# A change to a kernel

A Trainium2 kernel in raw Bass. Each change is traced through the code before it is run; then its result is given, and at the end why.

## The inputs

From the reference program:

~~~python
D_MODEL = 1024
BATCH = 1
SEQ = 2048
DEPTH = 1
DEC_BATCH = 8
DEC_SEQ = 16
PAST_LEN = 4096
CHUNK = 64
POOL_WINDOWS = (2, 4, 8, 16)
POOL_PAST = max(POOL_WINDOWS) - 1
POOL_WIDTH = D_MODEL // 4
POOL_GROUP = POOL_WIDTH // len(POOL_WINDOWS)
CONV_WIDTH = 3 * D_MODEL // 8
CONV_K = 31
SCONV_WIDTH = D_MODEL - POOL_WIDTH - CONV_WIDTH
SCONV_K = 3
MIX_WIDTH = POOL_WIDTH + CONV_WIDTH + SCONV_WIDTH
IN_WIDTH = POOL_WIDTH + 2 * CONV_WIDTH + 3 * SCONV_WIDTH
D_FF = -(-8 * D_MODEL // (3 * 256)) * 256
EPS = 1e-6
kernel_name = 'hybrid_pool_conv_streaming_step'
_drawn_inputs = setup_inputs
def setup_inputs(seed: int = 0) -> dict:
    key = jax.random.key(seed)
    ks = jax.random.split(key, 25)
    f32 = jnp.float32
    def nrm(k, shape, s):
        return jax.random.normal(k, shape, f32) * s
    D = D_MODEL
    return {
        'x_prompt': nrm(ks[0], (BATCH, SEQ, D), 1.0),
        'x_sample': nrm(ks[1], (DEC_BATCH, DEC_SEQ, D), 1.0),
        'c_prompt': nrm(ks[2], (BATCH, D), 1.0),
        'c_sample': nrm(ks[3], (DEC_BATCH, D), 1.0),
        'state_pool': nrm(ks[4], (DEPTH, DEC_BATCH, POOL_PAST, POOL_WIDTH), 1.0),
        'state_conv': nrm(ks[5], (DEPTH, DEC_BATCH, CONV_K - 1, CONV_WIDTH), 0.5),
        'state_sconv': nrm(ks[6], (DEPTH, DEC_BATCH, SCONV_K - 1, SCONV_WIDTH), 1.0),
        'w_ada': nrm(ks[7], (DEPTH, D, 6 * D), 0.5 * D ** -0.5),
        'b_ada': nrm(ks[8], (DEPTH, 6 * D), 0.02),
        'g_pre_mix': 1.0 + nrm(ks[9], (DEPTH, D), 0.05),
        'g_post_mix': 1.0 + nrm(ks[10], (DEPTH, D), 0.05),
        'g_pre_ffn': 1.0 + nrm(ks[11], (DEPTH, D), 0.05),
        'g_post_ffn': 1.0 + nrm(ks[12], (DEPTH, D), 0.05),
        'w_in': nrm(ks[13], (DEPTH, D, IN_WIDTH), D ** -0.5),
        'w_pool': nrm(ks[14], (DEPTH, len(POOL_WINDOWS), POOL_GROUP, POOL_GROUP), POOL_GROUP ** -0.5),
        's_pool': 1.0 + nrm(ks[15], (DEPTH, POOL_WIDTH), 0.05),
        'w_dw': nrm(ks[16], (DEPTH, CONV_K, CONV_WIDTH), CONV_K ** -0.5),
        'b_dw': nrm(ks[17], (DEPTH, CONV_WIDTH), 0.02),
        'ln_g': 1.0 + nrm(ks[18], (DEPTH, CONV_WIDTH), 0.05),
        'ln_b': nrm(ks[19], (DEPTH, CONV_WIDTH), 0.02),
        'w_sc': nrm(ks[20], (DEPTH, SCONV_K, SCONV_WIDTH), SCONV_K ** -0.5),
        'w_out': nrm(ks[21], (DEPTH, MIX_WIDTH, D), MIX_WIDTH ** -0.5),
        'w_gate': nrm(ks[22], (DEPTH, D, D_FF), D ** -0.5),
        'w_up': nrm(ks[23], (DEPTH, D, D_FF), D ** -0.5),
        'w_down': nrm(ks[24], (DEPTH, D_FF, D), D_FF ** -0.5),
    }
def setup_inputs(seed=0):
    import zlib
    import numpy as np
    out = dict(_drawn_inputs(seed))
    spreads = {}
    factors = {'g_post_mix': 3.474,
     'g_pre_ffn': 2.9,
     'g_post_ffn': 4.042,
     's_pool': 7.748,
     'b_dw': 8.0,
     'ln_g': 7.315,
     'ln_b': 37.401}
    for name, (base, spread) in spreads.items():
        noise = np.random.default_rng([zlib.crc32(name.encode()), seed]).standard_normal(out[name].shape)
        drawn = base * np.exp(spread * noise) if base else spread * noise
        out[name] = __import__('jax').numpy.asarray(drawn.astype(out[name].dtype))
    for name, factor in factors.items():
        out[name] = (out[name] * factor).astype(out[name].dtype)
    return out
~~~

## The kernel

This version passes the check below. Parts that the changes do not touch are left out, as marked.

~~~python
from contextlib import ExitStack
import concourse.bass as bass
from concourse import mybir
F32 = mybir.dt.float32
F32R = mybir.dt.float32r
BF16 = mybir.dt.bfloat16
ALU = mybir.AluOpType
ACT = mybir.ActivationFunctionType
P = 128
D = 1024
KD = D // P
T_SAMPLE, T_PROMPT = 128, 2048
SEQS, STEPS = 8, 16
TILES = (T_SAMPLE + T_PROMPT) // P
TB = 4
NT = [2, 3, 4, 4, 4]
NB = len(NT)
T0 = [sum(NT[:b]) for b in range(NB)]
assert sum(NT) == TILES
N = TB * P
RUNS = NT[0] * P // STEPS
EPS = 1e-6
ALIGN, OPERAND = 64, 1024
ROWS = 1 + SEQS
C_PAD, STRIPS = 32, 4
BIAS = C_PAD * (STRIPS - 1) + ROWS
MOD_K = BIAS + 1
WINDOWS = (2, 4, 8, 16)
PAST = max(WINDOWS) - 1
NPOOL, NCONV, NSC = 2, 3, 3
TAPS, STAPS = 31, 3
HIST, SHIST = TAPS - 1, STAPS - 1
NMIX = NPOOL + NCONV + NSC
FF = 2816
WSUM = N + 16
NF = FF // P
PAIRS = NF // 2
HALF = N // 2
KH = KD // 2
PRODUCTS = [("A11", "11", "A"), ("S2", "T2", "B"), ("S1", "T1", "C"), ("S3", "T3", "B"),
            ("A12", "21", "A"), ("S4", "22", "C"), ("A22", "T4", "B")]
NPROD = len(PRODUCTS)
QUARTERS = ["A11", "A12", "A21", "A22"]
SUMS = ["S2", "S4", "S3", "S1"]
# ... lines 45 to 56 stand in the diff
ORDER = [("a", 0), ("g", 0), ("a", 1), ("g", 1), ("a", 2), ("g", 2), ("h", 0), ("c", 0), ("b", 0),
         ("h", 1), ("c", 1), ("b", 1), ("h", 2), ("c", 2), ("b", 2), ("x", 0), ("x", 1)]
NIN = len(ORDER)
SLOT = {"a": 0, "g": 3, "h": 6, "c": 9, "b": 12}
COL0 = {"x": 0, "a": 256, "g": 640, "h": 1024, "b": 1408, "c": 1792}
Y = [("h", 0), ("g", 0), ("g", 1), ("h", 1), ("h", 2), ("a", 0), ("a", 1), ("a", 2)]
Y_ROW = {"g": 0, "a": NPOOL, "h": NPOOL + NCONV}
HIGH = {("h", 0): ("c", 0), ("h", 1): ("c", 1), ("h", 2): ("c", 2),
        ("a", 0): ("b", 1), ("a", 1): ("b", 2), ("a", 2): ("b", 0)}
NY1 = NPOOL + NSC
RING = 5
G_RING = 3
G_LAND = 4
LEAD = 3
EARLY = 6
PRE = 2 * KD
GROUPS = PRE // STRIPS
PART_READ = {part: GROUPS + 1 + n for n, part in enumerate((3, 4, 2, 5))}
PART_ROW = (0, 1, 2, 0, 1, 0)
FOURS = [6, 7, 8, 9, 4, 5, 10, 11]
FOUR_IN = {4: 0, 9: 1, 14: 2}
FOUR_BETWEEN = {1: 3, 6: 4}
FOUR_EARLY = {0: 5, 1: 6, 2: 7}
STREAM = [("in", 0, j_) for j_ in range(NIN)]
STREAM += [("in", 1, j_) for j_ in range(EARLY)]
for c_ in range(NB):
    STREAM += [("out", c_, k_) for k_ in range(NMIX)]
    if c_ + 1 < NB:
        STREAM += [("in", c_ + 1, j_) for j_ in range(0 if c_ else EARLY, NIN)]
    if c_:
        STREAM += [("dn", c_ - 1, k_) for k_ in range(NF)]
    if sliced(c_):
        STREAM += [("sg", c_, p_, i_) for p_ in range(PAIRS) for i_ in range(NPROD)]
    else:
        STREAM += [("gu", c_, m_, i_) for m_ in range(NF) for i_ in range(2)]
STREAM += [("dn", NB - 1, k_) for k_ in range(NF)]
TOTAL = len(STREAM)
PARTS0, PARTS1 = 4, RING
H_SLOTS = 14
PRE_PLACE, PRE_END = [H_SLOTS, 8, H_SLOTS + 4, H_SLOTS + 8], H_SLOTS + 12
def group_under(n):
    return max(g + 1 for g in range(GROUPS) if PRE_PLACE[g] <= H_SLOTS + n < PRE_PLACE[g] + STRIPS)
WARM = (10, 2, 1)
def whole(n):
    return n < PARTS0 or PARTS1 <= n < NIN
def splits(n):
    return sum(not whole(i) for i in range(n + 1))
UNIT = {key: n for n, key in enumerate(STREAM)}
# ... lines 105 to 118 left out
NORMS = [("M", 0), ("M", 1), ("F", 0)]
# ... lines 120 to 122 left out
        NORMS.append(("M", c_ + 1))
    NORMS.append(("F", c_))
    RES += [("mix", c_), ("ffn", c_ - 1)]
RES.append(("ffn", NB - 1))
CHUNKS_AFTER = {0: [0, 1], 1: [2], 2: [3], 3: [4], 4: [5], 5: [6], 6: [7]}
STATS_AT = [14, 14, 6, 6]
VAR_BEHIND = [4, 4, 2, 2]
ROW_AT = [17, 16, 8]
IN_FIRST, IN_BETWEEN, IN_EARLY, IN_OUT = 7, 1, 10, 2
IN_PROJ = [None, (6, 4), (3, 5), (3, 5), (3, 5)]
IN_DOWN = [None, 1, 2, 3]
IN_GATE_UP = [6, 4, 1, 1]
HEAD = 8
F_AFTER = {12: (0, 1), 13: (2, 3), 14: (4, 5), 15: (6, 7)}
ADA_PAIR = (0, 1, 0, 0, 1, 1)
C_ID, C_EPS, C_NHALF = 0, P, P + TB
C_END = C_NHALF + TB
E_ONES, E_CNT = 0, P
E_FOLD = E_CNT + NPOOL * PAST
E_END = E_FOLD + ROWS
Q_G1, Q_G2, Q_SP, Q_WDW, Q_BDW, Q_LG, Q_LB, Q_WSC = 0, 8, 16, 18, 18 + 93, 114, 117, 120
Q_END = Q_WSC + 9
class Steps:
    def __init__(self, sem):
        self.sem, self.n = sem, 0
    def step(self, instruction):
        instruction.then_inc(self.sem, 1)
        self.n += 1
        return self.n
def norm(kind, b):
    return NORMS.index((kind, b))
def tiles_before_norm(q):
    return sum(NT[b] for _, b in NORMS[:q])
def by_channel(q):
    return NORMS[q][0] == "M" and NORMS[q][1] >= 2
def loads_before_norm(q):
    return sum(NT[b] for kind, b in NORMS[:q] if kind == "M" and b < 2)
def turned(q):
    return NORMS[q][0] == "F" and NORMS[q][1] >= 1
def normalised(q):
    return sum(not by_channel(i) for i in range(q))
# ... lines 164 to 171 stand in the diff
MOD_AT = ({0: (0, 1), 1: (2, 3), 2: (4, 5), 3: (6, 7)}, {12: (0, 1, 2), 13: (3, 4, 5), 14: (6, 7)})
HIGH_AT = ({4: ("11",), 5: ("21",), 6: ("22",), 9: ("T1",), 10: ("T3",), 11: ("T2",), 13: ("T4",)},
           {14: ("11",), 15: ("21", "22"), 17: ("T1",), 18: ("T3",), 19: ("T2",), 20: ("T4",)})
LOW_AT = ({5: ("11", "+T1"), 6: ("21", "+T3"), 7: ("22", "+T2"), 8: ("+T4",), 10: ("T1",), 11: ("T3",), 12: ("T2",), 14: ("T4",)},
          {15: ("11", "+T1"), 16: ("21", "+T3", "22", "+T2"), 17: ("+T4",), 18: ("T1",), 19: ("T3",), 20: ("T2",), 21: ("T4",)})
TERMS = {"T1": ("12", "11"), "T3": ("22", "12"), "T2": ("22", "T1"), "T4": ("21", "T2")}
SUM_ORDER = ["T1", "T3", "T2", "T4"]
def by_combos(q):
    return NORMS[q][0] == "F" and sliced(NORMS[q][1])
def combos_before(q):
    return sum(by_combos(i) for i in range(q))
def h_before(q):
    return KD * sum(not by_combos(i) for i in range(q))
def pair_at(b, p):
    return PAIRS * sum(sliced(i) for i in range(b)) + p
def g_store(b, i):
    slot, n = 0, 0
    slots = 2 if sliced(b) else G_LAND
    for b_ in range(b + 1):
        for i_ in range(PAIRS if sliced(b_) else NF):
            if (b_, i_) > (b, i):
                break
            n += i_ % (2 if sliced(b_) else G_LAND) == i % slots
    return i % slots, 16 * n
def turns(q):
    return sum(turned(i) for i in range(q))
def turned_tiles(q):
    return sum(NT[NORMS[i][1]] for i in range(q) if turned(i))
def tiles_before_res(r):
    return sum(NT[b] for _, b in RES[:r])
def tile_order(r):
    kind, b = RES[r]
    return {2: [0, 1], 3: [1, 0, 2] if kind == "ffn" else [0, 1, 2], 4: [0, 3, 1, 2] if kind == "ffn" else [0, 1, 2, 3]}[NT[b]]
BY_TILE = [r for r in range(len(RES)) if sliced(RES[r][1])]
def tile_ends(r, i):
    return (TB - 1) * BY_TILE.index(r) + i + 1
def res_tile(r, t):
    return tiles_before_res(r) + tile_order(r).index(t) + 1
def res_all(r):
    return tiles_before_res(r + 1)
def evac_count(b, j):
    return NIN * b + j + 1
# ... lines 214 to 217 left out
def build(nc, x_all, x_cols, c_all, consts, consts_a, cols, gpost, b_ada, w_ada, w_mix, w_pool, w_gu, w_dn,
# ... lines 219 to 221 left out
    with ctx:
# ... lines 223 to 264 left out
        xt = sb("xt", [P, TB, D])
# ... lines 266 to 354 left out
        turn_landed = sem("turn_landed")
# ... lines 356 to 390 left out
        sums_stored = sem("sums_stored")
# ... lines 392 to 468 left out
        def in_bank(b, j):
            if b == 1 and j == NIN - 1:
# ... lines 471 to 482 left out
                return x_chunk(k)
            return h_f[:, k % 2, :]
        def turned_chunk(q, k):
            return xt[:, 0:NT[NORMS[q][1]], k * P:(k + 1) * P]
        def by_tile(ap):
            return ap.rearrange("p (t m) -> p t m", m=P)
        def x_chunk(k):
            return xt[:, :, :].rearrange("p t d -> p (t d)").rearrange("p (k n) -> p k n", k=KD)[:, k, :]
        def norm_row(b):
            return ps[:, stat_bank(b - 1, 2), 0:N]
        def gu_bank(m, i):
            return (6 if m % 2 else 0) + i
        block = ctx.enter_context(nc.Block())
        @block.sync
        def _(sp):
            def source(n):
                key = STREAM[n]
                if key[0] == "in":
                    return w_mix[key[2]]
                if key[0] == "out" and Y[key[2]][0] == "g":
                    return w_fold[Y[key[2]][1]]
                if key[0] == "out":
                    return w_mix[NIN + key[2]]
                if key[0] == "gu":
                    return w_gu[2 * key[2] + key[3]]
                if key[0] == "sg":
                    part = PRODUCTS[key[3]][0]
                    return w_sums[key[2], SUMS.index(part)] if part in SUMS else w_quarter[key[2], QUARTERS.index(part)]
                return w_dn[key[2]]
            def load(*key):
                n = UNIT[key]
                if n >= RING:
                    sp.wait_ge(w_used, last_in_slot(n) + 1 if n != WIDER + RING else n - RING + 1)
                    if n == WIDER + RING:
                        sp.wait_ge(z_ready, NCONV * 2)
                        sp.wait_ge(states_stored, 48)
                else:
                    sp.wait_ge(pre_used, group_under(n))
                if key[0] == "out" and key[1] == 0 and Y[key[2]][0] == "g":
                    p = Y[key[2]][1]
# ... lines 523 to 530 stand in the diff
            def load_quarters(p):
                if p:
                    sp.wait_ge(sums_stored, 16 * p)
                else:
                    sp.wait_ge(h_lo_ready, h_before(norm("F", 0)))
                    sp.wait_ge(fold_stored[0], 16)
                    sp.wait_ge(fold_stored[1], 16)
                sp.dma_start(s_stage[:, :, :], w_quarter[p].rearrange("q p d -> p q d")).then_inc(quarters_landed, 16)
            def load_g(b, k):
                at, w = NF * b + k, NT[b] * P
                if k == 0:
                    for i in range(2 if sliced(b) else G_LAND):
                        n = (PAIRS if sliced(b) else NF) - 1 - i
                        if b < NB - 1:
                            sp.wait_ge(g_stored[g_store(b, n)[0]], g_store(b, n)[1])
                    if b != NB - 2:
                        sp.wait_ge(turn_landed, 16 * STRIPS * STRIPS * turns(norm("F", min(b + 1, NB - 1)) + 1))
                if b == NB - 1 and k % 2 == 0:
                    sp.wait_ge(g_stored[g_store(b, k // 2)[0]], g_store(b, k // 2)[1])
                if at >= G_LAND:
                    sp.wait_ge(g_lo_ready, at - G_LAND + 1)
                sp.dma_start(down_rings(b)[0][:, at % G_LAND, 0:w], g_mem[b % 2, k, :, 0:w]).then_inc(gf_landed[at % G_LAND], 16)
            def load_x(b):
                for t in range(NT[b]):
                    sp.dma_start(xt[:, t, :], x_v[:, T0[b] + t, :]).then_inc(x_landed, 16)
            def load_res(src, b):
                for t in range(NT[b]):
                    sp.dma_start(xr[:, t, :], src[:, T0[b] + t, :]).then_inc(res_landed, 16)
            def store(dst, kind, b):
                sp.wait_ge(res_tiles, res_all(RES.index((kind, b))))
                sp.dma_start(dst[:, T0[b]:T0[b] + NT[b], :], xr[:, 0:NT[b], :]).then_inc(stored, 16)
            def wait_stored(kind, b):
                sp.wait_ge(stored, 16 * (RES.index((kind, b)) + 1))
            sp.dma_start(c_sb[:, :, :], c_all).then_inc(c_landed, 16)
            load_x(0)
            sp.dma_start(con[:, :], consts).then_inc(ident_landed, 16)
            sp.dma_start(col[:, :], cols).then_inc(const_landed, 16)
            for i in range(STRIPS):
                sp.dma_start(pre[:, PRE_PLACE[i // STRIPS] + i % STRIPS, :], w_ada[i]).then_inc(pre_landed[0], 16)
            sp.dma_start(mod[BIAS:MOD_K, :, :], b_ada[:, 0:3]).then_inc(bias_landed[0], 16)
            sp.dma_start(con_a[:, :], consts_a).then_inc(const_landed, 16)
            for i in range(STRIPS, PRE):
                if i == PRE - STRIPS:
                    for j in range(PARTS0):
                        load("in", 0, j)
                sp.dma_start(pre[:, PRE_PLACE[i // STRIPS] + i % STRIPS, :], w_ada[i]).then_inc(pre_landed[i // STRIPS], 16)
            def load_four(f):
                if f >= 2:
                    sp.wait_ge(four_used, f - 1)
                for i in range(STRIPS):
                    sp.dma_start(four_place(f, i), w_ada[STRIPS * FOURS[f] + i]).then_inc(four_landed[f], 16)
            for j in range(PARTS0, NIN):
# ... lines 583 to 601 left out
                if j == 13:
                    for p in range(NPOOL):
                        sp.dma_start(fold[:, p, :], w_mix[NIN + Y.index(("g", p))]).then_inc(fold_landed, 16)
# ... lines 605 to 618 left out
            def turn_back(b, pieces):
                q, n = norm("F", b), NT[b]
                if 0 in pieces:
                    sp.wait_ge(turn_full, turned_tiles(q + 1))
                for i in pieces:
                    a, s = divmod(i, STRIPS)
                    src = strips(turn_of(b)[:, 0:n, :].rearrange("p t (k m) -> p (t k) m", k=KD), a)[:, :, C_PAD * s:C_PAD * (s + 1)]
                    dst = strips(xt[:, 0:n, :].rearrange("p t (k m) -> p (t k) m", k=KD), s)[:, :, C_PAD * a:C_PAD * (a + 1)]
                    sp.dma_start(dst, src).then_inc(turn_landed, 16)
# ... lines 628 to 632 left out
                sp.dma_start((gate1, gate2)[i][:, :], gates[i, 0:1, :].to_broadcast([P, D])).then_inc(gate_landed[i], 16)
                for q in range(SEQS):
                    sp.dma_start((gate1_first, gate2_first)[i][q * STEPS:(q + 1) * STEPS, :],
                                 gates[i, q + 1:q + 2, :].to_broadcast([STEPS, D])).then_inc(gate_landed[i], 16)
            def store_states(last):
                b = NB - 1 if last else 0
                sp.wait_ge(z_ready, NCONV * (b + 1))
                sp.wait_ge(pooled_ready, NPOOL * (b + 1))
                sp.wait_ge(yc_ready, NSC * (b + 1))
                n = NT[b] * P
                for src, dst in (((xa[:, :, n:n + PAST], o_pool_p), (u[:, :, n:n + HIST], o_conv_p),
                                  (su[:, :, n:n + SHIST], o_sconv_p)) if last else
                                 ((xa_s[:, :, :, :], o_pool_s), (u_s[:, :, 0:SEQS, :], o_conv_s),
                                  (su_s[:, :, 0:SEQS, :], o_sconv_s))):
                    sp.dma_start(dst, src).then_inc(states_stored, 16)
            for c in range(NB):
                for k in range(NMIX):
                    load("out", c, k)
                    if c == 0 and k == 1:
                        sp.wait_ge(four_used, len(FOURS))
                        for i, dst in enumerate((gate1, gate2)):
                            sp.dma_start(dst[0:ROWS, :], gpost[i:i + 1, :].to_broadcast([ROWS, D])).then_inc(gpost_landed, 16)
                        load_res(x_v, 0)
                    if c == 0 and k == NMIX - 2:
                        store_gate(0)
                if c + 1 < NB:
                    for j in range(0 if c else EARLY, NIN):
                        load("in", c + 1, j)
                        if c == 0 and j == EARLY:
                            load_gate(0)
                        if c == 0 and j == NIN - 3:
                            store_gate(1)
                        if c == 0 and j == NIN - 1:
                            load_gate(1)
                        if c == 0 and j == EARLY + 2:
                            store_states(False)
                        if j == 12:
                            store(x1_v, "mix", c)
                        if j == 15 and c:
                            wait_stored("mix", c)
                            sp.wait_ge(xn_ready, normalised(norm("F", c) + 1))
                            load_res(x1_v, c - 1)
                        if c:
                            turn_back(c, turn_pieces(c, j))
                if c:
                    for k in range(NF):
                        load("dn", c - 1, k)
                        load_g(c - 1, k)
                        if c == NB - 1 and k == 11:
                            store(x1_v, "mix", c)
                        if c == NB - 1 and k == 14:
                            wait_stored("mix", c)
                            sp.wait_ge(xn_ready, normalised(norm("F", c) + 1))
                            load_res(x1_v, c - 1)
                        if c == NB - 1:
                            turn_back(c, turn_pieces(c, k))
                for m in range(PAIRS if sliced(c) else NF):
                    if sliced(c):
                        for i in range(NPROD):
                            load("sg", c, m, i)
                    else:
                        load("gu", c, m, 0)
                        load("gu", c, m, 1)
                    if m == (2 if sliced(c) else 4) and c + 2 < NB:
                        if by_combos(norm("F", c)):
                            sp.wait_ge(c_lo_ready, NPROD * (combos_before(norm("F", c)) + 1))
                        elif turned(norm("F", c)):
                            sp.wait_ge(h_lo_ready, h_before(norm("F", c) + 1))
                        else:
                            sp.wait_ge(t_full, KD * transposed(norm("F", c) + 1))
                            sp.wait_ge(states_stored, 16 * 3)
                        if c:
                            sp.wait_ge(res_tiles, res_all(RES.index(("ffn", c - 1))))
                        sp.dma_start(xt[:, :, :].rearrange("p t d -> p (t d)"), x_cols[c]).then_inc(cols_landed, 16)
                    if m == (3 if sliced(c) else 7) and c:
                        store(y_v, "ffn", c - 1)
                    if m == (4 if sliced(c) else 9):
                        if c:
                            wait_stored("ffn", c - 1)
                        else:
                            wait_stored("mix", 0)
                            sp.wait_ge(xn_ready, normalised(norm("F", 0) + 1))
                        if c + 2 < NB:
                            for t in range(NT[c + 2]):
                                sp.dma_start(xr[:, t, :], x_v[:, T0[c + 2] + t, :]).then_inc(sq_landed, 16)
                        else:
                            load_res(*((x_v, c + 1) if c + 1 < NB else (x1_v, c)))
                    if m == (8 if sliced(c) else 17) and c + 2 < NB:
                        sp.wait_ge(x_ssq, tiles_before_norm(norm("M", c + 2) + 1))
                        load_res(x_v, c + 1)
                    if m == (8 if sliced(c) else 15) and c == NB - 2:
                        store_states(True)
            for k in range(NF):
                load("dn", NB - 1, k)
                load_g(NB - 1, k)
            r = RES.index(("ffn", NB - 1))
            for t in tile_order(r)[:-1]:
                sp.wait_ge(res_tiles, res_tile(r, t))
# ... lines 731 to 739 left out
        def _(pe):
# ... lines 741 to 744 left out
            def ada_group(g):
                if g >= 2:
                    pe.wait_ge(ada_read, g - 1)
                pe.wait_ge(pre_landed[g], 16 * STRIPS)
                for k in range(KD):
                    strip = C_PAD * (k % STRIPS)
                    out = ps[strip:strip + C_PAD, ada_bank(g), :].rearrange("p (a n) -> p a n", a=STRIPS)
                    last = nc.tensor.matmul(out, c_s[:, k, :], pre[:, PRE_PLACE[g]:PRE_PLACE[g] + STRIPS, k * P:(k + 1) * P],
                                            start=k < STRIPS, stop=k >= STRIPS, tile_position=(0, strip),
                                            skip_group_check=True)
                last.then_inc(pre_used, 1)
            def ada_units(f):
                q = FOURS[f]
                g, k0 = STRIPS * q // KD, STRIPS * q % KD
# ... lines 759 to 762 left out
                pe.wait_ge(four_landed[f], 16 * STRIPS)
                for h in range(2):
                    for i in range(STRIPS):
                        strip = C_PAD * i
                        last = nc.tensor.matmul(ps[strip:strip + C_PAD, 2 + 2 * ADA_PAIR[g] + h, :], c_s[:, k0 + i, :],
                                                four_place(f, i)[:, 512 * h:512 * h + 512], start=k0 == 0,
                                                stop=k0 + STRIPS == KD, tile_position=(0, strip), skip_group_check=True)
# ... lines 770 to 845 left out
            def project(b, j):
# ... lines 847 to 861 left out
                by_columns(n, ps[:, in_bank(b, j), 0:w], q, w, j == (PARTS0 if b == 0 else 0), b == 1 and j == NIN - 1)
            def by_rows(r, tiles, units, before=None):
                for t in tiles:
                    for n, high, low, first, end, parts, count in units:
                        c, bank = slice(t * P, (t + 1) * P), sum_bank(r, t)
                        if first and before is not None:
# ... lines 868 to 871 left out
                        for st, mv, one, two in ((high, high_of(n), first, False), (high, low_of(n), False, False),
# ... lines 873 to 880 left out
            def mix_out(c, k):
                n, r = UNIT["out", c, k], RES.index(("mix", c))
                def before(t):
# ... lines 884 to 888 left out
                    elif sliced(c - 1):
                        last = pair_at(c - 1, PAIRS - 1) + 1
# ... lines 891 to 910 left out
            def down(b, ks):
                r, units = RES.index(("ffn", b)), []
                rings = down_rings(b)
                for k in ks:
                    at = NF * b + k
                    units.append((UNIT["dn", b, k], rings[1][:, at % G_RING, :], rings[2][:, at % G_RING, :], k == 0, k == NF - 1,
                                  g_lo_ready, at + 1))
                def before(t):
                    bank = sum_bank(r, t)
                    if b == NB - 1:
                        last = pair_at(b, PAIRS - 1) + 1
# ... lines 922 to 930 left out
                    else:
                        pe.wait_ge(mix_read, res_all(r - 1))
                        if bank == 0:
                            pe.wait_ge(evac_done, evac_count(b + 2, NIN - 1))
# ... lines 935 to 938 left out
            def product(b, p, i):
                n, at = UNIT["sg", b, p, i], pair_at(b, p)
                combo_at, f = COMBOS.index(PRODUCTS[i][1]), norm("F", b)
                for g in range(2):
                    if p == 0 and i < 3 and g == 0:
# ... lines 944 to 948 left out
                        if not sliced(b - 1) and bank == 0:
                            pe.wait_ge(evac_done, evac_count(b + 1, NIN - 1))
# ... lines 951 to 975 left out
            def gate_up(b, m):
                q, w = norm("F", b), NT[b] * P
                for i in range(2):
                    n = UNIT["gu", b, m, i]
                    if m >= 2:
                        pe.wait_ge(g_ready if i else silu_ready, ff_count(b, m - 2))
                    elif m == 0 and b == 0:
                        pe.wait_ge(evac_done, evac_count(1, NIN - 2))
                    elif m == 0 and b + 1 < NB:
                        pe.wait_ge(evac_done, evac_count(b + 1, NIN - 2 + i))
# ... lines 986 to 1045 left out
            for j in range(PARTS0, NIN):
# ... lines 1047 to 1052 left out
            pe.wait_ge(evac_done, evac_count(0, NIN - 1))
# ... lines 1054 to 1072 left out
            for c in range(NB):
                for k in range(NMIX):
                    mix_out(c, k)
                if c + 1 < NB:
                    for j in range(0 if c else EARLY, NIN):
# ... lines 1078 to 1081 left out
                        if c == 0:
                            for ch in F_AFTER.get(j, ()):
# ... lines 1084 to 1087 left out
                for m in range(PAIRS if sliced(c) else NF):
# ... lines 1089 to 1105 left out
        def _(act):
# ... lines 1107 to 1110 left out
            def ahead(*key):
                n = UNIT[key] + LEAD
# ... lines 1113 to 1142 left out
            def mix_squares(kind, b):
# ... lines 1144 to 1146 left out
                for i, t in enumerate(tile_order(r)):
                    if r in BY_TILE and i < NT[b] - 1:
                        act.wait_ge(tile_done, tile_ends(r, i))
                    else:
                        act.wait_ge(w_used, UNIT[("out", b, NMIX - 1) if kind == "mix" else ("dn", b, NF - 1)] + 1)
# ... lines 1152 to 1155 left out
            def modulate(q, k):
# ... lines 1157 to 1165 left out
                elif turned(q):
                    act.wait_ge(turn_landed, 16 * STRIPS * STRIPS * turns(q + 1))
# ... lines 1168 to 1181 left out
            def h_split(q, k):
                w = NT[NORMS[q][1]] * P
                act.wait_ge(t_read, KD * q + k + 1)
                if by_channel(q) and k == 0:
                    b = NORMS[q][1]
                    act.wait_ge(w_used, UNIT[("sg", b - 2, PAIRS - 1, NPROD - 1) if sliced(b - 2) else ("gu", b - 2, NF - 1, 1)] + 1)
                if q == norm("F", 0):
                    act.wait_ge(*((h_free, k + 1) if k < KD - 1 else (w_used, UNIT["in", 1, NIN - 1] + 1)))
                if turned(q):
                    b = NORMS[q][1]
                    act.wait_ge(w_used, UNIT["in", b + 1, NIN - 1] + 1)
# ... lines 1193 to 1263 left out
            def hidden_high(b, k):
# ... lines 1265 to 1267 left out
                if at >= G_RING:
                    b0, k0 = divmod(at - G_RING, NF)
                    act.wait_ge(w_used, UNIT["dn", b0, k0] + 1)
                nc.scalar.activation(g_hi[:, at % G_RING, 0:w], gf[:, at % G_LAND, 0:w], ACT.Copy).then_inc(g_hi_ready, 1)
            def store_sums(key):
                if key in SUMS_KEPT_AT:
                    p = SUMS_KEPT_AT[key]
                    act.wait_ge(sums_made, p + 1)
                    nc.scalar.dma_start(w_sums[p].rearrange("q p d -> p q d"), s_stage[:, :, :]).then_inc(sums_stored, 16)
# ... lines 1277 to 1285 left out
            def combo_high(q, name):
                b, first = NORMS[q][1], NPROD * combos_before(q)
                if name == "11":
                    act.wait_ge(t_read, KD * (q + 1))
                    act.wait_ge(w_used, UNIT[("in", b + 1, NIN - 1) if b + 1 < NB else ("sg", b - 1, PAIRS - 1, NPROD - 1)] + 1)
                    if b == SUMMED + 1:
                        act.wait_ge(sums_stored, 16 * PAIRS)
# ... lines 1293 to 1295 left out
            def first_copies(b, p):
                n, at = UNIT["sg", b, p, 0], pair_at(b, p)
# ... lines 1298 to 1351 left out
            for j in range(NIN):
# ... lines 1353 to 1376 left out
            spread_ones()
            ada_out(FOURS[7] // 2)
            mean_out(0)
            for i in range(NY1):
                y_split(0, i)
            centred_squares(0)
            ahead("in", 1, 3)
            evacuate(1, 3)
            var_out(0)
            ahead("in", 1, 4)
            evacuate(1, 4)
            conformer_out(0)
            ahead("in", 1, 5)
            evacuate(1, 5)
            for c in range(NB):
                for k in range(NMIX):
                    ahead("out", c, k)
                    store_sums(("out", c, k))
                    if k == 0 and c:
                        if sliced(c - 1):
                            store_pair(c - 1, PAIRS - 1)
                        else:
                            store_chunk(c - 1, NF - 1)
                    if 0 < c < NB - 1:
                        for ch in CHUNKS_AFTER.get(k, []):
                            modulate(norm("M", c + 1), ch)
                            h_split(norm("M", c + 1), ch)
                    elif c and k >= NMIX - G_RING:
                        hidden_high(c - 1, k - (NMIX - G_RING))
                if c + 1 < NB:
                    j0 = 0 if c else EARLY
                    for j in range(j0, NIN):
                        if j == j0:
                            mix_squares("mix", c)
                        ahead("in", c + 1, j)
                        store_sums(("in", c + 1, j))
                        if c == 0 and j == NIN - 1:
                            for ch in range(KD):
                                h_split(norm("F", 0), ch)
                        evacuate(c + 1, j)
# ... lines 1417 to 1426 stand in the diff
                            hidden_high(c - 1, j - (NIN - 2))
                if c:
                    if c + 1 == NB:
                        mix_squares("mix", c)
                    for k in range(NF):
                        ahead("dn", c - 1, k)
                        store_sums(("dn", c - 1, k))
                        if k + 2 < NF and (k or c < NB - 1):
                            hidden_high(c - 1, k + 2)
                        if c + 1 == NB and k == 4:
                            for i, t in enumerate(tile_order(RES.index(("mix", c)))):
                                x_square(norm("F", c), t, i)
                        if c + 1 == NB and k == 6:
                            for t in range(NT[c]):
                                x_normalise(norm("F", c), t)
                        if sliced(c):
                            for ch in MOD_AT[c == NB - 1].get(k, ()):
                                modulate(norm("F", c), ch)
                            for name in HIGH_AT[c == NB - 1].get(k, ()):
                                combo_high(norm("F", c), name)
                        else:
                            for ch in f_chunks(c, k):
                                modulate(norm("F", c), ch)
                                h_split(norm("F", c), ch)
                if c:
                    mix_squares("ffn", c - 1)
                for m in range(PAIRS if sliced(c) else NF):
                    for i in range(NPROD if sliced(c) else 0):
                        ahead("sg", c, m, i)
                        if i == 0:
                            if m:
                                silu_21(c, m - 1)
                            first_copies(c, m)
                        elif i == 2 and m:
                            store_pair(c, m - 1)
                        elif i == 4:
                            silu_22(c, m)
                            silu_11(c, m)
                        elif i == 6:
                            silu_12(c, m)
# ... lines 1467 to 1483 left out
                    if sliced(c):
                        if m == PAIRS - 1:
                            silu_21(c, m)
                    else:
                        for i in range(2):
                            ahead("gu", c, m, i)
                        if m == STATS_AT[c] + VAR_BEHIND[c] - 1:
                            sum_split(c + 1, 3)
                        act.wait_ge(w_used, UNIT["gu", c, m, 0] + 1)
# ... lines 1493 to 1501 left out
                        store_sums(("gu", c, m))
# ... lines 1503 to 1521 left out
            store_pair(NB - 1, PAIRS - 1)
            for k in range(NF):
                if k + LEAD < NF:
                    ahead("dn", NB - 1, k)
# ... lines 1526 to 1578 left out
        def _(dve):
# ... lines 1580 to 1597 left out
            def ahead(*key):
                n = UNIT[key] + LEAD
# ... lines 1600 to 1632 left out
            def turn_tile(b, t):
                q = norm("F", b)
                dve.wait_ge(xn_ready, normalised(q + 1))
                if t == 0 and b < NB - 1:
                    for i in range(2 if sliced(b - 1) else G_LAND):
                        slot, n = g_store(b - 1, (PAIRS if sliced(b - 1) else NF) - 1 - i)
# ... lines 1639 to 1641 left out
                if t == 0:
                    dve.wait_ge(turn_landed, 16 * STRIPS * STRIPS * turns(q))
# ... lines 1644 to 1673 left out
            def add_first(out, b, p, i, g, done):
                at = pair_at(b, p)
                dve.wait_ge(r1_ready, 2 * at + 1 + g)
                dve.wait_ge(*((w_used, UNIT["sg", b, p, i] + 1) if g else (gate_full, NPROD * at + i + 1)))
                tt(out, chain(i, g), r1[:, at % 2, g, :], ALU.add).then_inc(done, 1)
            def behind_product(b, p, i):
# ... lines 1680 to 1690 left out
                elif i == 4:
# ... lines 1692 to 1697 left out
                    dve.wait_ge(w_used, UNIT["sg", b, p, i] + 1)
                    tt(g_quad(p, 0, 0), chain(4, 1), s11[:, :], ALU.mult).then_inc(g11_ready, 1)
                elif i == 5:
                    for g in range(2):
                        dve.wait_ge(u2_ready, 2 * at + g + 1)
                        dve.wait_ge(*((w_used, UNIT["sg", b, p, i] + 1) if g else (gate_full, NPROD * at + i + 1)))
# ... lines 1704 to 1753 left out
            def mixing(b):
                first = b == 0
                c0 = P if first else 0
# ... lines 1757 to 1763 left out
                def runs(ap):
                    return ap.rearrange("p (s t) -> p s t", t=STEPS) if first else ap
                def tokens(kind, j):
                    return runs(pslot(kind, j)[:, 0:w])
                def conv_in(j, k):
                    return u_s[:, j, :, k:k + STEPS] if first else u[:, j, k:k + w]
                def short_in(j, k):
                    return su_s[:, j, :, k:k + STEPS] if first else su[:, j, k:k + w]
                def keep_history(buf, j, n_hist, src=None):
                    own.step(nc.vector.tensor_copy(buf[:, j, 0:n_hist], buf[:, j, np_:np_ + n_hist] if src is None else src))
                def glu(j):
# ... lines 1775 to 1777 left out
                    if first:
# ... lines 1779 to 1786 left out
                def tap(j, k, at):
                    z = src = raw_in("a", j)
                    if first:
# ... lines 1790 to 1805 left out
                def short_conv(j):
# ... lines 1807 to 1810 left out
                    if first:
# ... lines 1812 to 1826 left out
                    if b < NB - 1:
                        keep_history(su, j, SHIST, su_s[:, j, RUNS - 1, STEPS:] if first else None)
# ... lines 1829 to 1845 left out
                def pooling(c):
# ... lines 1847 to 1851 left out
                    if first:
# ... lines 1853 to 1867 left out
                    if first:
# ... lines 1869 to 1914 left out
                if b < NB - 1:
                    dve.wait_ge(z_ready, NCONV * (b + 1))
                    if first:
                        dve.wait_ge(four_used, len(FOURS) - 1)
                    for j in range(NCONV):
                        keep_history(u, j, HIST, u_s[:, j, RUNS - 1, STEPS:] if first else None)
# ... lines 1921 to 1932 left out
            def sum_z(b):
                dve.wait_ge(z_ready, NCONV * (b + 1))
                dve.wait_ge(evac_done, evac_count(b, NIN - 1))
# ... lines 1936 to 1986 left out
            for j in range(NIN):
# ... lines 1988 to 1998 left out
            finish(mixer)
            ahead("in", 1, 2)
            centre(0)
            y_rest(0, 0, NY1)
            ahead("in", 1, 3)
            mixer = mixing(1)
            advance(mixer, 5)
            normalise(0)
            ahead("in", 1, 4)
            dve.wait_ge(gpost_landed, 32)
            gate(0)
            advance(mixer, 3)
            y_rest(0, NY1, NMIX)
            ahead("in", 1, 5)
            for c in range(NB):
                for k in range(NMIX):
                    ahead("out", c, k)
                    if ("out", c, k) in SUMS_AT:
                        weight_sums(SUMS_AT["out", c, k])
                    if c == 0:
                        advance(mixer, IN_OUT)
                    if 0 < c < NB - 1:
                        for ch in CHUNKS_AFTER.get(k, []):
                            h_rest(norm("M", c + 1), ch)
                    elif c and k >= NMIX - G_RING:
                        hidden_low(c - 1, k - (NMIX - G_RING))
                if c:
                    mixer = mixing(c + 1) if c + 1 < NB else None
                if c + 1 < NB:
                    j0 = 0 if c else EARLY
                    for j in range(j0, NIN):
                        if j == j0 and sliced(c):
                            for i in range(NT[c]):
                                weigh("mix", c, i)
                        ahead("in", c + 1, j)
                        if ("in", c + 1, j) in SUMS_AT:
                            weight_sums(SUMS_AT["in", c + 1, j])
                        if j == j0 + 1 and sliced(c):
                            for i in range(NT[c]):
# ... lines 2038 to 2045 stand in the diff
                        if c == 0:
                            for ch in F_AFTER.get(j, ()):
                                modulate_samples(norm("F", 0), ch)
                        if c == 0 and j == NIN - 1:
                            for ch in range(KD):
                                h_rest(norm("F", 0), ch)
                        first, count = IN_PROJ[c + 1]
                        if j >= first and j != j0 + 1:
                            advance(mixer, count)
                        if c and j >= NIN - 2:
                            hidden_low(c - 1, j - (NIN - 2))
                if c:
                    if c + 1 == NB:
                        for i in range(NT[c]):
                            weigh("mix", c, i)
                    for k in range(NF):
                        ahead("dn", c - 1, k)
                        if ("dn", c - 1, k) in SUMS_AT:
                            weight_sums(SUMS_AT["dn", c - 1, k])
                        if k + 2 < NF and (k or c < NB - 1):
                            hidden_low(c - 1, k + 2)
                        if c + 1 == NB and k < NT[c]:
                            join("mix", c, k)
                        if c + 1 == NB and k == 7:
                            for t in range(NT[c]):
                                turn_tile(c, t)
                        if sliced(c):
                            for name in LOW_AT[c == NB - 1].get(k, ()):
                                combo_low(norm("F", c), name)
                        else:
                            for ch in f_chunks(c, k):
                                h_rest(norm("F", c), ch)
                        if c + 1 < NB:
                            advance(mixer, IN_DOWN[c])
                if c and sliced(c):
                    for i in range(NT[c - 1]):
                        weigh("ffn", c - 1, i)
                elif c:
                    residual("ffn", c - 1)
                for m in range(PAIRS if sliced(c) else NF):
                    for i in range(NPROD if sliced(c) else 0):
                        ahead("sg", c, m, i)
# ... lines 2088 to 2114 left out
                    if sliced(c):
                        if m == PAIRS - 1:
                            last_quad(c, m)
                        continue
                    for i in range(2):
                        ahead("gu", c, m, i)
# ... lines 2121 to 2148 left out
                    dve.wait_ge(w_used, UNIT["gu", c, m, 1] + 1)
                    tt(g_out[:, m % G_LAND, 0:w], ps[:, gu_bank(m, 1), 0:w], s_buf[:, m % 2, 0:w], ALU.mult).then_inc(g_ready, 1)
                    if ("gu", c, m) in SUMS_AT:
                        weight_sums(SUMS_AT["gu", c, m])
            hidden_low(NB - 1, 0)
            hidden_low(NB - 1, 1)
            for k in range(NF):
                if k + LEAD < NF:
                    ahead("dn", NB - 1, k)
# ... lines 2158 to 2162 left out
def kernel(x_prompt, x_sample, c_prompt, c_sample, state_pool, state_conv, state_sconv,
# ... lines 2164 to 2183 left out
    for i in range(STRIPS):
# ... lines 2185 to 2203 left out
    pairs = w_gu.reshape(PAIRS, 2, 2, P, 2, KH * P)
    w_quarter = np.stack([pairs[:, r, :, :, h].transpose(0, 2, 1, 3).reshape(PAIRS, P, D)
# ... lines 2206 to 2228 left out
    aps.append(nc.dram_tensor("w_sums", (PAIRS, len(SUMS), P, D), F32, kind="Internal").ap())
# ... lines 2230 to 2239 left out
~~~

## The check

Each version is built for the chip and then run in the instruction-level simulator with its race detector on. The run must end, and the outputs must be finite and agree with the reference within bounds. A version can fail by a data race, a semaphore race, a deadlock, NaN or inf, wrong values, a read of memory that it has not written, or a refusal by the build. The simulator fills memory that was never written with NaN and refuses most reads of bytes that still belong to an earlier tile.

## Change 1, to the kernel above

~~~diff
--- before.py
+++ after.py
@@ -45,12 +45,15 @@
 COMBOS = ["11", "21", "22", "T1", "T3", "T2", "T4"]
 PLACE = {"11": (0, 0), "12": (0, 2), "21": (KH, 0), "22": (KH, 2), "T1": (0, 0), "T3": (0, 2), "T2": (KH, 2), "T4": (KH, 0)}
 CHAIN_BANK = {"A": 0, "C": 2, "B": 4}
-QUARTERS_AT = {("gu", 0, 10): 0, ("gu", 0, 21): 1, ("in", 2, 3): 2, ("in", 2, 11): 3, ("dn", 0, 3): 4, ("dn", 0, 17): 5,
-               ("gu", 1, 3): 6, ("gu", 1, 8): 7, ("gu", 1, 12): 8, ("gu", 1, 16): 9, ("gu", 1, 20): 10}
-SUMS_AT = {("gu", 0, 16): 0, ("out", 1, 2): 1, ("in", 2, 2): 2, ("in", 2, 11): 3, ("dn", 0, 6): 4, ("dn", 0, 18): 5,
-           ("gu", 1, 3): 6, ("gu", 1, 7): 7, ("gu", 1, 11): 8, ("gu", 1, 15): 9, ("gu", 1, 19): 10}
-SUMS_KEPT_AT = {("gu", 0, 17): 0, ("out", 1, 3): 1, ("in", 2, 3): 2, ("in", 2, 12): 3, ("dn", 0, 8): 4, ("dn", 0, 20): 5,
-                ("gu", 1, 4): 6, ("gu", 1, 8): 7, ("gu", 1, 12): 8, ("gu", 1, 16): 9, ("gu", 1, 20): 10}
+QUARTERS_AT = {("gu", 1, 2): 0, ("gu", 1, 6): 1, ("gu", 1, 10): 2, ("gu", 1, 14): 3, ("gu", 1, 18): 4,
+               ("in", 3, 1): 5, ("in", 3, 8): 6, ("in", 3, 14): 7,
+               ("dn", 1, 4): 8, ("dn", 1, 10): 9, ("dn", 1, 16): 10}
+SUMS_AT = {("gu", 1, 2): 0, ("gu", 1, 6): 1, ("gu", 1, 10): 2, ("gu", 1, 14): 3, ("gu", 1, 18): 4,
+           ("in", 3, 2): 5, ("in", 3, 9): 6, ("in", 3, 15): 7,
+           ("dn", 1, 5): 8, ("dn", 1, 11): 9, ("dn", 1, 17): 10}
+SUMS_KEPT_AT = {("gu", 1, 3): 0, ("gu", 1, 7): 1, ("gu", 1, 11): 2, ("gu", 1, 15): 3, ("gu", 1, 19): 4,
+                ("in", 3, 3): 5, ("in", 3, 10): 6, ("in", 3, 16): 7,
+                ("dn", 1, 6): 8, ("dn", 1, 12): 9, ("dn", 1, 18): 10}
 def sliced(b):
     return NT[b] == TB
 SUMMED = 1
@@ -164,8 +167,8 @@
 def transposed(q):
     return sum(not by_channel(i) and not turned(i) for i in range(q))
 def turn_pieces(c, k):
-    first = 4 * (k - (11 if c == NB - 1 else NIN - 4))
-    return [i for i in range(first, first + 4) if 0 <= i < STRIPS * STRIPS]
+    first = 3 * (k - 11)
+    return [i for i in range(first, first + 3 if k < NIN - 2 or c == NB - 1 else STRIPS * STRIPS) if 0 <= i < STRIPS * STRIPS]
 def f_chunks(c, k):
     at = (k - 6) // 2 if k % 2 == 0 else -1
     return [at] if 0 <= at < KD else []
@@ -523,8 +526,8 @@
                     sp.wait_ge(fold_made, p + 1)
                     sp.dma_start(w_fold[p], fold[:, p, :]).then_inc(fold_stored[p], 16)
                     sp.wait_ge(fold_stored[p], 16)
-                if key == ("sg", SUMMED + 1, 0, 0):
-                    sp.wait_ge(sums_stored, 16 * PAIRS)
+                if key[0:2] == ("sg", SUMMED + 1) and key[3] == 0:
+                    sp.wait_ge(sums_stored, 16 * (key[2] + 1))
                 if key[0:3] in QUARTERS_AT and key[3:] in ((), (0,)):
                     load_quarters(QUARTERS_AT[key[0:3]])
                 sp.dma_start(raw_of(n), source(n)).then_inc(w_landed[slot(n)], 16)
@@ -1417,10 +1420,10 @@
                         if c == 0:
                             for ch in F_AFTER.get(j, ()):
                                 modulate(norm("F", 0), ch)
-                        if j == j0 + 3:
+                        if j == j0 + (1 if sliced(c) else 3):
                             for t in range(NT[c]):
                                 x_square(norm("F", c), t)
-                        if j == j0 + 5:
+                        if j == j0 + (3 if sliced(c) else 5):
                             for t in range(NT[c]):
                                 x_normalise(norm("F", c), t)
                         if c and j >= NIN - 2:
@@ -2038,8 +2041,9 @@
                                 join("mix", c, i)
                         elif j == j0 + 1:
                             residual("mix", c)
-                        if c and j in (j0 + 7, j0 + 8):
-                            for t in range(2 * (j - j0 - 7), min(NT[c], 2 * (j - j0 - 7) + 2)):
+                        first = j0 + (5 if sliced(c) else 7)
+                        if c and j in (first, first + 1):
+                            for t in range(2 * (j - first), min(NT[c], 2 * (j - first) + 2)):
                                 turn_tile(c, t)
                         if c == 0 and j == j0 + 2:
                             gate(1)
~~~

### Trace

1. Hunks in order.
- H1: `QUARTERS_AT`, `SUMS_AT`, `SUMS_KEPT_AT` move later: pairs 0-4 into ("gu",1,*), 5-7 into ("in",3,*), 8-10 into ("dn",1,*). Touches `s_stage`, `w_sums`, `quarters_landed`, `sums_made`, `sums_stored`.
- H2: `turn_pieces` now gives 3 pieces per trip from k=11. Touches `xt`, `turn_of(b)`, `turn_landed`, `turn_full`.
- H3: the SP wait on `sums_stored` becomes per pair, 16*(p+1), before ("sg",2,p,0).
- H4: ACT `x_square`/`x_normalise` move to j0+1 / j0+3 for sliced c. Touches `xr`, `res_tiles`, `xn_ready`.
- H5: DVE `turn_tile` moves to j0+5, j0+6 for sliced c.

2. Constants. NT=[2,3,4,4,4], so sliced(b) holds for b=2,3,4. NB=5, NIN=17, NF=22, PAIRS=11, SUMMED=1. Stream order for c=1: out 1, in 2, dn 0, gu 1. For c=2: out 2, in 3, dn 1, sg 2. All new keys precede ("sg",2,0,0).

3. Are all new keys reached? SP `load` matches `key[0:3]` for in, dn, and gu with i=0. DVE tests `SUMS_AT` for "in", "dn", "gu"; ACT calls `store_sums` for the same three. ("in",3,16) has j=16<17; ("dn",1,18) has k<22. Each table has values 0..10 once, in stream order, so `sums_stored` still ends at 176.

4. H2 counts. The expression is `range(first, X)` with X = `first + 3` if (k<15 or c==NB-1), else 16.
- c=1..3, j loop: j=10 gives range(-3,0), empty. j=11: 0,1,2; 12: 3,4,5; 13: 6,7,8; 14: 9,10,11. j=15: first=12, range(12,16) = 12..15. j=16: first=15, range(15,16) = [15].
- Piece 15 is issued at j=15 and again at j=16: 17 DMAs per turn.
- c=4, k loop: k=11..15 give 0..14; k=16: range(15,18) filtered gives [15]; k=17: first=18, empty. That is 16 DMAs.
- Old code: c<4 had first=4*(j-13), pieces at j=13..16, 16 DMAs, matching `16 * STRIPS * STRIPS * turns(...)` = 256 per turn.

5. The disagreement with the constant. Turn c=1 now adds 17*16=272 to `turn_landed`, against waits of 256 per turn. Totals: 272, 544, 816, 1072 against waits 256, 512, 768, 1024. No wait is short of increments, so this gives no hang.

6. What does the duplicate write? In `turn_back`, i=15 gives a=3, s=3; both DMAs write `strips(xt..., 3)[:, :, 96:128]` of each 128-column chunk. Between them SP runs, at j=16, `load("in", 2, 16)`, which waits only on `w_used`, and `turn_back` with pieces [15], where `0 in pieces` is false and so no wait is issued. Nothing waits on `turn_landed` between the two. The Trainium skill, DMA: Bandwidth & Descriptors, states that two DMAs on one queue are not ordered and that only the completion semaphore orders them. These are two unordered writes to the same SBUF bytes.

7. Could `w_used` order them indirectly? At j=16, n=UNIT["in",2,16]; the wait is for PE to have consumed an earlier unit in the same slot, an ("in",2,*) projection. No printed line makes those projections depend on `turn_landed`. The printed waiters on `turn_landed` are ACT `modulate` for norm F,1 (dn loop, f_chunks from k=6), DVE `turn_tile`, and SP `load_g`; the waits among them that cover this turn all come after j=16. The write-write pair is unordered on every schedule.

8. The waits themselves. The first wait for turn 1 is SP `load_g(0, 0)`: b=0≠NB-2, `wait_ge(turn_landed, 256*turns(norm("F",1)+1))` = 256, with 17 DMAs issued. The value 256 is an intermediate of a 272 total and can be met while one DMA, for example piece 14, is unlanded. The same DMA page says only the full count means all data landed. ACT `modulate` then reads `turned_chunk` after the same 256. This is a semaphore race, and it is met after the duplicate DMA is issued, since `load_g(0,0)` follows j=16 in SP order. For c=2 the surplus grows: 512 is met with 15 of the 17 new DMAs.

9. H1, `s_stage` chain. SP `load_quarters(p)` waits `sums_stored>=16p`; ACT stores pair p-1 after `sums_made>=p`. Pair 0: load at ("gu",1,2), sum at DVE after gu m=2, store at ACT m=3. Pair 1 loads at m=6, needing the store at m=3; ACT m=3 needs `w_used` of gu(1,3,0), loaded earlier. DVE at m=2 needs quarters 0, issued by SP before the unit gu(1,2,0). No cycle. Pair 5: load at in(3,1), needs store 4 at gu(1,19), earlier. Sum at in(3,2), store at in(3,3). DVE at j=2 has run `ahead` for n+3=in(3,5), which SP loads after in(3,1) without needing DVE j=2's sum. Pair 10: load dn(1,16), sum 17, store 18. Each load follows the prior store by at least two units.

10. Does `s_stage` overlap something live later? `combo_high` for b=2, name "11", waits `sums_stored>=176`. This suggests that the combo buffers share space with `s_stage`. `HIGH_AT[False]` places "11" at k=4 of the dn loop for c=2, that is ("dn",1,4). ACT's own `store_sums` for pairs 9 and 10 now stand at k=6... pair 8 at k=6, pair 9 at 12, pair 10 at 18, all after k=4 in ACT program order. At k=4 only pairs 0..7 are stored: 128<176. ACT waits for increments only its later instructions make. This is a certain deadlock at c=2, dn k=4. In the old tables the last store was at ("gu",1,20), before it.

11. H3. `load("sg",2,p,0)` waits 16(p+1) with several stores possibly in flight; each store follows the previous one's completion through `load_quarters`, so the count is exact. It lies past the hang of step 10.

12. H4, H5. For c=2, ACT `x_square` at j=1 needs DVE `join` at j=1, printed under `j == j0 + 1 and sliced(c)`. The bodies of `x_square` and `join` are left out. DVE `turn_tile` at j=5,6 waits `xn_ready`, raised at ACT j=3, and SP's j=11 wait on `turn_full` waits for it. For c=1, `turn_tile` stays at j=7,8, before j=11. These only act at c≥2.

13. Ranking. In run order, c=1's in-loop comes first: the duplicated piece 15 at j=15 and j=16 writes the same `xt` bytes with no ordering, on every schedule. Next is the ambiguous 256 wait in `load_g(0,0)`, which a detector could report as a semaphore race. The ACT self-deadlock at c=2, dn k=4 is certain but a full block later, and is met first only if neither earlier fault is flagged. The forecast is a data race on `xt` from the duplicated DMA.

Verdict before the run: it fails with a data race (chance of passing: 2 in 100).

### Result

The version failed with a data race.

~~~text
RaceCondition: Single-core race (core 0)
WRITE(xt) without proper synchronization with prior op WRITE(xt) that updates turn_landed to 256, but this WRITE only waited on turn_landed >= 48. Both are SDMA packets (numbered per (queue, engine) ring, over the whole run, in the order their producers registered them): prior is packets on HWDGE queue of SP (qSPDynamicHW) engines 0,1,2,3,4,5,6,7,8,9,10,11,12,13,14,15 (#235 on engine 0); current is packets on HWDGE queue of SP (qSPDynamicHW) engines 0,1,2,3,4,5,6,7,8,9,10,11,12,13,14,15 (#237 on engine 0): same ring (engine 0), but no packet from #235 up to (not including) #237 carries DMB or  [cut]
Prior Instruction I-431 :  SP DMACopy out=[dt.float32@xt_set+393312:[[4096, 32], [128, 24], [1, 32]]] in=[dt.float32@turn_set+393312:[[4096, 32], [128, 24], [1, 32]]] queue=qSPDynamicHW mode=Copy oob_is_err=True cce_op=AluOpType.bypass single_packet=False ant_dge_precooked=False  update:S[turn_landed]+=16
Current Instruction I-434 :  SP DMACopy out=[dt.float32@xt_set+393312:[[4096, 32], [128, 24], [1, 32]]] in=[dt.float32@turn_set+393312:[[4096, 32], [128, 24], [1, 32]]] queue=qSPDynamicHW mode=Copy oob_is_err=True cce_op=AluOpType.bypass single_packet=False ant_dge_precooked=False  update:S[turn_landed]+=16
~~~

## Trying a fix

Steps 4 and 6 found it: I-431, raising `turn_landed` to 256, and I-434 are piece 15's two copies into `xt`. `turn_pieces` must issue each piece once. Step 10's deadlock also needs mending: all eleven stores must precede `combo_high` at ("dn", 1, 4).

~~~diff
--- before.py
+++ after.py
@@ -47,12 +47,12 @@
 CHAIN_BANK = {"A": 0, "C": 2, "B": 4}
 QUARTERS_AT = {("gu", 1, 2): 0, ("gu", 1, 6): 1, ("gu", 1, 10): 2, ("gu", 1, 14): 3, ("gu", 1, 18): 4,
-               ("in", 3, 1): 5, ("in", 3, 8): 6, ("in", 3, 14): 7,
-               ("dn", 1, 4): 8, ("dn", 1, 10): 9, ("dn", 1, 16): 10}
+               ("out", 2, 0): 5, ("out", 2, 5): 6, ("in", 3, 2): 7,
+               ("in", 3, 7): 8, ("in", 3, 12): 9, ("dn", 1, 0): 10}
 SUMS_AT = {("gu", 1, 2): 0, ("gu", 1, 6): 1, ("gu", 1, 10): 2, ("gu", 1, 14): 3, ("gu", 1, 18): 4,
-           ("in", 3, 2): 5, ("in", 3, 9): 6, ("in", 3, 15): 7,
-           ("dn", 1, 5): 8, ("dn", 1, 11): 9, ("dn", 1, 17): 10}
+           ("out", 2, 0): 5, ("out", 2, 5): 6, ("in", 3, 2): 7,
+           ("in", 3, 7): 8, ("in", 3, 12): 9, ("dn", 1, 0): 10}
 SUMS_KEPT_AT = {("gu", 1, 3): 0, ("gu", 1, 7): 1, ("gu", 1, 11): 2, ("gu", 1, 15): 3, ("gu", 1, 19): 4,
-                ("in", 3, 3): 5, ("in", 3, 10): 6, ("in", 3, 16): 7,
-                ("dn", 1, 6): 8, ("dn", 1, 12): 9, ("dn", 1, 18): 10}
+                ("out", 2, 1): 5, ("out", 2, 6): 6, ("in", 3, 3): 7,
+                ("in", 3, 8): 8, ("in", 3, 13): 9, ("dn", 1, 1): 10}
 def sliced(b):
     return NT[b] == TB
@@ -169,5 +169,5 @@
 def turn_pieces(c, k):
     first = 3 * (k - 11)
-    return [i for i in range(first, first + 3 if k < NIN - 2 or c == NB - 1 else STRIPS * STRIPS) if 0 <= i < STRIPS * STRIPS]
+    return [i for i in range(first, first + 3) if 0 <= i < STRIPS * STRIPS]
 def f_chunks(c, k):
     at = (k - 6) // 2 if k % 2 == 0 else -1
~~~

Trips 11 to 16 now issue sixteen distinct pieces, so each turn adds exactly 256. The last store stands at ("dn", 1, 1), three trips before `combo_high` waits for 176. Each `load_quarters` in the moved part comes at least four units after the previous store's trip, beyond its `LEAD` of 3, so the ring should not close a cycle. The remaining risk is the left-out bodies: `x_square`, `turn_tile`, and whatever else shares `s_stage` in block 2. Chance of passing: 72 in 100.

The patched version passed the check.

The run confirms that sixteen distinct pieces per turn end the double write. It passed with all hunks together, so the moved tables were not tested alone, and the patched version was not run on a chip. The patch cures the race and removes the printed deadlock without an added wait. It gives up the change's late places for pairs 5 to 10, whose last store now stands at ("dn", 1, 1).

## Why change 1 failed

The Trainium skill's page DMA: Bandwidth & Descriptors decides the race: one queue does not order two writes, and only the completion semaphore does. Before the change, four pieces per trip, at j=13 to 16 or, for c=4, at k=11 to 14, gave each piece once, so no byte of a turn was written twice and 256 was the full count.

A chip is exposed too: both writes copy the same source, but 272 increments against a wait of 256 can release SP's `load_g` before every piece has fully landed (not run).

The second fault, step 10's deadlock, was not run: an engine that waits for a count that only its own later instructions can raise never continues. The old last store, at ("gu", 1, 20), came before that wait.

The trace in hindsight. Steps 4 and 6 decided the case and hold: the double issue of piece 15 and its bytes are what the message reports. The result settles step 13's doubt: the double write is reported before the ambiguous 256 wait. Step 6 rested on the left-out `strips`, and step 7 on the left-out `last_in_slot` and PE lines. Step 10's overlap of the combo buffers with `s_stage` was a guess; its deadlock follows from printed lines. Step 12 rested on the left-out `x_square` and `join`; the patched version keeps those hunks and passes. Step 1's three pieces per trip is wrong at the end: for c=1 to 3, step 4 counts four at j=15 and one at j=16. Step 3's end value of 176 is only the count of the table entries; by step 10 this version stops at 128. Step 11's several stores in flight contradict its own next clause: each store follows the completion of the previous one, so at most one is in flight.

To carry over. When a formula that spreads DMA pieces over loop trips is changed, list its output for every trip, the boundary trips above all. Check that each piece appears once, or that a wait on the first copy's completion stands before the second. Check each semaphore wait against the total issued: an increment that the wait does not count must be ordered after the wait or after the increments that it counts.
